# A change to a kernel

A Trainium2 kernel in Tile for eight cores. Each change is traced through the code before it is run; then its result is given, and at the end why.

## The inputs

From the reference program:

~~~python
D_MODEL = 1024
BATCH = 1
SEQ = 256
DEPTH = 2
GRID_W = 64
N_MEM = 256
HEAD_DIM = 64
NORM_EPS = 1e-6
MEM_HEADS = 4
MEM_DIM = MEM_HEADS * HEAD_DIM
MIX_DIM = D_MODEL - MEM_DIM
NA_HEADS = MIX_DIM // HEAD_DIM
NA_WIN_H = 8
NA_WIN_W = 16
NA_QBLK_W = 16
NA_KBLK_W = NA_QBLK_W + NA_WIN_W
NA_IN = 3 * MIX_DIM + MEM_DIM
GLA_HEADS = 4
GLA_DK = MIX_DIM // 2 // GLA_HEADS
GLA_DV = MIX_DIM // GLA_HEADS
GLA_GATE_RANK = 16
GLA_TAU = 16.0
GLA_CHUNK = 64
GLA_IN = 2 * GLA_HEADS * GLA_DK + 2 * MIX_DIM + 2 * GLA_GATE_RANK + MEM_DIM
N_GROUPS = 4
EXPERTS_PER_GROUP = 8
N_EXPERTS = N_GROUPS * EXPERTS_PER_GROUP
TOP_K = 2
EXPERT_FF = 512
MOE_BLOCK = 256
N_NA_LAYERS = (DEPTH + 1) // 2
N_GLA_LAYERS = DEPTH // 2
kernel_name = "hybrid_na_gla_hmoe_encoder"
_drawn_inputs = setup_float32
def setup_float32(seed: int = 0) -> dict:
    key = jax.random.key(0)
    ks = jax.random.split(key, 21)
    nrm = lambda k, shape, s: jax.random.normal(k, shape, jnp.float32) * s
    D = D_MODEL
    return {
        "x": nrm(ks[0], (BATCH, SEQ, D), 1.0),
        "mem": nrm(ks[1], (BATCH, N_MEM, D), 1.0),
        "mem_norm": 1.0 + nrm(ks[2], (D,), 0.02),
        "final_norm": 1.0 + nrm(ks[3], (D,), 0.02),
        "norm_mix": 1.0 + nrm(ks[4], (DEPTH, D), 0.02),
        "norm_ffn": 1.0 + nrm(ks[5], (DEPTH, D), 0.02),
        "w_mem_kv": nrm(ks[6], (DEPTH, D, 2 * MEM_DIM), D ** -0.5),
        "w_out": nrm(ks[7], (DEPTH, D, D), D ** -0.5),
        "na_w_in": nrm(ks[8], (N_NA_LAYERS, D, NA_IN), D ** -0.5),
        "na_rpb": nrm(ks[9], (N_NA_LAYERS, NA_HEADS, 2 * NA_WIN_H - 1, 2 * NA_WIN_W - 1), 0.1),
        "gla_w_in": nrm(ks[10], (N_GLA_LAYERS, D, GLA_IN), D ** -0.5),
        "gla_gate_up": nrm(ks[11], (N_GLA_LAYERS, 2, GLA_GATE_RANK, GLA_HEADS * GLA_DK), GLA_GATE_RANK ** -0.5),
        "gla_gate_bias": nrm(ks[12], (N_GLA_LAYERS, 2, GLA_HEADS * GLA_DK), 0.1),
        "gla_out_norm": 1.0 + nrm(ks[13], (N_GLA_LAYERS, GLA_DV), 0.02),
        "moe_w_group": nrm(ks[14], (DEPTH, D, N_GROUPS), D ** -0.5),
        "moe_b_group": nrm(ks[15], (DEPTH, N_GROUPS), 0.01),
        "moe_w_router": nrm(ks[16], (DEPTH, D, N_EXPERTS), D ** -0.5),
        "moe_b_router": nrm(ks[17], (DEPTH, N_EXPERTS), 0.01),
        "moe_w1": nrm(ks[18], (DEPTH, N_EXPERTS, D, EXPERT_FF), D ** -0.5),
        "moe_w3": nrm(ks[19], (DEPTH, N_EXPERTS, D, EXPERT_FF), D ** -0.5),
        "moe_w2": nrm(ks[20], (DEPTH, N_EXPERTS, EXPERT_FF, D), EXPERT_FF ** -0.5),
    }
def setup_float32(seed=0):
    import zlib
    import numpy as np
    out = dict(_drawn_inputs(seed))
    spreads = {}
    factors = {'mem_norm': 8.0,
     'final_norm': 27.043,
     'moe_b_group': 29.672,
     'na_rpb': 4.206,
     'gla_gate_up': 4.6,
     'gla_gate_bias': 8.0,
     'gla_out_norm': 31.44,
     'moe_b_router': 8.0,
     'norm_ffn': 2.672}
    for name, (base, spread) in spreads.items():
        noise = np.random.default_rng([zlib.crc32(name.encode()), seed]).standard_normal(out[name].shape)
        drawn = base * np.exp(spread * noise) if base else spread * noise
        out[name] = __import__('jax').numpy.asarray(drawn.astype(out[name].dtype))
    for name, factor in factors.items():
        out[name] = (out[name] * factor).astype(out[name].dtype)
    return out
def setup_inputs():
    return {k: jnp.asarray(v).astype(jnp.bfloat16) for k, v in setup_float32(0).items()}
~~~

## The kernel

This version passes the check below. Parts that the changes do not touch are left out, as marked.

~~~python
import numpy as np
from concourse import mybir
import concourse.bass as bass
A8 = ("core_a", "core_b", "hbm")
BF, F32, F16 = mybir.dt.bfloat16, mybir.dt.float32, mybir.dt.float16
AF = mybir.ActivationFunctionType
OP = mybir.AluOpType
X = mybir.AxisListType.X
G8 = [list(range(8))]
EPS = 1e-6
NEG = -30000.0
def input_shard_spec():
    return {
        "moe_w1": (None, A8, None, None),
        "moe_w3": (None, A8, None, None),
        "moe_w2": (None, A8, None, None),
        "w_out": (None, None, A8),
        "moe_w_group": (None, A8, None),
        "moe_w_router": (None, A8, None),
    }
def _consts():
    i = np.arange(128)
    ident = np.eye(128, dtype=np.float32)
    J = np.zeros((128, 128), np.float32)
# ... lines 25 to 30 left out
    maskrev = np.concatenate([m[::-1], m[::-1]], 0)
    maskrev = np.tile(maskrev, (1, 4))
    U = (i[:, None] < i[None, :]).astype(np.float32)
    ones = np.ones((128, 128), np.float32)
    iota = np.tile(np.arange(64, dtype=np.float32)[None, :] - 64.0, (128, 1))
    MU = np.ones((128, 2, 256), np.float32)
    ML = np.zeros((128, 2, 64), np.float32)
# ... lines 38 to 46 left out
    return a.astype(ml_dtypes.bfloat16), b.astype(ml_dtypes.bfloat16)
def kernel(tc, ins, outs):
    with tc.manual_schedule():
        _program(tc, ins, outs)
def _program(tc, ins, outs):
    nc = tc.nc
    V, S, P, T, SY = nc.vector, nc.scalar, nc.gpsimd, nc.tensor, nc.sync
    ET = mybir.EngineType
    SYNC = mybir.DependencyInfo(mybir.DependencyClass.Sync, mybir.DependencyReason.DATA)
# ... lines 56 to 58 left out
    with (
        tc.tile_pool(name="sb", bufs=1) as sb,
        tc.tile_pool(name="wt", bufs=4) as wt,
        tc.tile_pool(name="ps", bufs=8, space=bass.MemoryType.PSUM) as pp,
    ):
        def t(shape, dt, name, tag=None):
            return sb.tile(shape, dt, name=name, tag=tag or name)
        def ps(shape, dt, name):
            return pp.tile(shape, dt, name=name, tag="ps")
        x = t([128, 2, 1024], BF, "x")
        mem = t([128, 2, 1024], BF, "mem")
        src = t([128, 2, 1024], BF, "src", "sl")
        CA = t([128, 640], BF, "CA")
        CB = t([128, 960], BF, "CB")
        grow = t([40, 128], BF, "grow")
# ... lines 74 to 76 left out
        S.preload_act_table_set("natural_log_exp_and_others")
        S.dma_start(out=CA[:], in_=dca[:, :])
        SY.dma_start(out=x[:, 1], in_=xv[:, 1])
        S.dma_start(out=grow[0:16, :], in_=ins["norm_mix"][:].rearrange("l (k p) -> (l k) p", p=128))
        S.dma_start(out=grow[16:32, :], in_=ins["norm_ffn"][:].rearrange("l (k p) -> (l k) p", p=128))
        S.dma_start(out=grow[32:40, :], in_=ins["mem_norm"][:].rearrange("(k p) -> k p", p=128))
        pid = SY.partition_id()
        pidv = V.partition_id()
        pidp = P.partition_id()
        wq = t([128, 8, 128], BF, "wq")
        wkk = t([128, 8, 128], BF, "wkk")
        wv = t([128, 8, 128], BF, "wv")
# ... lines 89 to 103 left out
        rb = t([128, 2, 2, 160], BF, "rb")
# ... lines 105 to 116 left out
        P.dma_start(out=wrt[:, :, 0:4], in_=ins["moe_w_group"][:].rearrange("l p f -> p l f"))
        P.dma_start(out=wrt[:, :, 4:36], in_=ins["moe_w_router"][:].rearrange("l p f -> p l f"))
        rbias = t([128, 2, 36], BF, "rbias")
        P.dma_start(out=rbias[:, :, 0:4], in_=ins["moe_b_group"][:].unsqueeze(0).to_broadcast([128, 2, 4]))
        P.dma_start(out=rbias[:, :, 4:36], in_=ins["moe_b_router"][:].unsqueeze(0).to_broadcast([128, 2, 32]))
        ident = CA[:, 0:128]
        maskrev = CA[:, 384:640]
# ... lines 124 to 126 left out
        MU = CB[:, 320:832].rearrange("p (j i) -> p j i", j=2)
        ML = CB[:, 832:960].rearrange("p (j i) -> p j i", j=2)
        W1, W3, W2 = {}, {}, {}
        flight = []
        DEPTH = 4
        def wload(dst, src):
            d = SY.dma_start(out=dst, in_=src)
            if len(flight) >= DEPTH:
                tc.add_manual_dep(d.ins, flight[-DEPTH].name, SYNC, reason="bounded weight loads in flight")
            flight.append(d.ins)
        def load_pair(l, pr):
            es = (2 * pr, 2 * pr + 1)
            for nm, D in (("w1", W1), ("w3", W3)):
                for e in es:
                    D[l, e] = wt.tile([128, 8, 512], BF, name=nm)
# ... lines 142 to 144 left out
            for e in es:
                W2[l, e] = wt.tile([128, 4, 1024], BF, name="w2")
# ... lines 147 to 172 left out
        gub = t([32, 2, 96], BF, "gub")
        gu = t([32, 2, 96], F32, "gu")
        P.memset(gub[:], 0.0)
        P.dma_start(out=gub[0:16, 0, :], in_=ins["gla_gate_up"][0, 0, :, bass.ds(hdp * 96, 96)])
        P.dma_start(out=gub[16:32, 1, :], in_=ins["gla_gate_up"][0, 1, :, bass.ds(hdp * 96, 96)])
        gbb = t([1, 2, 96], BF, "gbb")
        P.dma_start(out=gbb[:], in_=ins["gla_gate_bias"][:, :, bass.ds(hdp * 96, 96)])
        onb = t([128, 96], BF, "onb")
        P.dma_start(out=onb[:], in_=ins["gla_out_norm"][:, bass.ds((pidp % 2) * 96, 96)].to_broadcast([128, 96]))
        fnb = t([128, 128], BF, "fnb")
        P.dma_start(out=fnb[:], in_=ins["final_norm"][bass.ds(pidp * 128, 128)].unsqueeze(0).to_broadcast([128, 128]))
        epst = t([128, 1], F32, "epst")
        V.memset(epst[:], EPS)
        onesf = t([128, 128], F32, "onesf")
        V.memset(onesf[:], 1.0)
        onesr = t([1, 256], BF, "onesr")
        V.memset(onesr[:], 1.0)
        identf = t([128, 128], F32, "identf")
        V.tensor_copy(identf[:], ident)
        gT_ps = ps([128, 40], BF, "gT_ps")
        T.transpose(gT_ps[:], grow[:], ident[0:40, 0:40])
        gT = t([128, 40], F32, "gT")
        V.tensor_copy(gT[:], gT_ps[:])
        gmix0, gffn, gmem = gT[:, 0:8], (gT[:, 16:24], gT[:, 24:32]), gT[:, 32:40]
        gsrc = t([128, 8], F32, "gsrc")
        hi6v = (pidv + 2) // 8
        V.tensor_copy(gsrc[:], gT[:, bass.ds(hi6v * 32, 8)])
        junk = t([128, 1024], F32, "junk")
        junkv = t([128, 1024], BF, "junkv", "Tbig0")
        junk2 = t([128, 256], F32, "junk2")
        ssq = t([128, 6], F32, "ssq")
        rs4 = t([128, 6], F32, "rs4")
        S.activation(junk[:], x[:, 0], AF.Square, accum_out=ssq[:, 0:1])
        def psq(a, i, j):
            V.scalar_tensor_tensor(junkv[:], a[:, i], 1.0, a[:, i], OP.mult, OP.mult, accum_out=ssq[:, j:j + 1])
        xh = t([128, 8, 256], F16, "xh")
        xl = t([128, 8, 256], F16, "xl")
        sh = t([128, 8, 256], F16, "sh")
        sl = t([128, 8, 256], F16, "Tyrecv")
        def rsqrt(dst, src, n):
            S.activation(dst, src, AF.Ln, bias=epst[:], scale=1.0 / n)
            S.activation(dst, dst, AF.Exp, scale=-0.5)
        def hilo(k2, a, g, hi, lo):
            xp = ps([128, 2, 256], F32, "xp")
            for kk in range(2):
                k = 2 * k2 + kk
                for i in range(2):
                    T.matmul(xp[:, kk, 128 * i:128 * i + 128], a[:, i, 128 * k:128 * k + 128], ident, start=True, stop=True)
            for kk in range(2):
                k = 2 * k2 + kk
                S.activation(hi[:, k], xp[:, kk], AF.Copy, scale=g[:, k:k + 1])
            for kk in range(2):
                k = 2 * k2 + kk
                V.scalar_tensor_tensor(lo[:, k], xp[:, kk], g[:, k:k + 1], hi[:, k], OP.mult, OP.subtract)
        for k2 in range(4):
            hilo(k2, x, gmix0, xh, xl)
        S.activation(junk[:], x[:, 1], AF.Square, accum_out=ssq[:, 1:2])
        for k2 in range(4):
            hilo(k2, src, gsrc, sh, sl)
        S.activation(junk[:], src[:, 0], AF.Square, accum_out=ssq[:, 2:3])
# ... lines 233 to 235 left out
        rss = rs4[:, 2:4]
# ... lines 237 to 242 left out
        for k in range(8):
            T.matmul(k_ps[:], wkk[:, k], sh[:, k], start=(k == 0), stop=False)
            T.matmul(k_ps[:], wkk[:, k], sl[:, k], start=False, stop=(k == 7))
        def bcrow(cols, name):
            p = ps([128, 256], F32, name + "_ps")
            for i in range(2):
                T.matmul(p[:, 128 * i:128 * i + 128], cols[:, i:i + 1].to_broadcast([128, 128]), identf[:], start=True, stop=True)
            return p
        Js = t([128, 128], BF, "Js")
        V.tensor_copy(Js[:], CA[:, bass.ds(hi6v * 128 + 128, 128)])
        bias = t([128, 2, 2, 256], BF, "bias", "bias")
        for h in range(2):
            for qt in range(2):
                r0 = rb[:, h, qt, 0:157]
                win = bass.AP(r0.tensor, r0.offset, [list(r0.ap[0]), [31, 4], [1, 64]])
                V.tensor_tensor(bias[:, h, qt].rearrange("p (a b) -> p a b", a=4), win,
                                maskrev.rearrange("p (a b) -> p a b", a=4), OP.add)
        bcs_ps = bcrow(rss, "bcs")
        bcx_ps = bcrow(rsx, "bcx")
        qT = t([128, 256], F32, "qT")
        kT = t([128, 256], F32, "kT")
# ... lines 264 to 266 left out
        v0 = t([128, 2, 128], F16, "v0")
# ... lines 268 to 271 left out
        ident16 = t([128, 128], F16, "ident16")
# ... lines 273 to 276 left out
            for qt in range(2):
                T.matmul(s_ps[h][:, qt], qT[hh, 128 * qt:128 * qt + 128], kT[hh, :], start=True, stop=False)
                T.matmul(s_ps[h][:, qt], Js[:], bias[:, h, qt], start=False, stop=True)
        v_ps = ps([128, 2, 128], F32, "v_ps")
        for i in range(2):
            for k in range(8):
                T.matmul(v_ps[:, i], sh[:, k, 128 * i:128 * i + 128], wv[:, k], start=(k == 0), stop=False)
                T.matmul(v_ps[:, i], sl[:, k, 128 * i:128 * i + 128], wv[:, k], start=False, stop=(k == 7))
        nm = [t([128, 2], F32, f"nm{h}") for h in range(2)]
        sm = [t([128, 2], F32, f"sm{h}") for h in range(2)]
        pr_ = [t([128, 2, 256], F32, f"pr{h}") for h in range(2)]
# ... lines 288 to 291 left out
        for h in range(2):
            for qt in range(2):
                S.activation(pr_[h][:, qt], s_ps[h][:, qt], AF.Exp, bias=nm[h][:, qt:qt + 1], accum_out=sm[h][:, qt:qt + 1])
            S.activation(v0[:, h], v_ps[:, h], AF.Copy, scale=rss[:, h:h + 1])
        def norm_transpose(h):
            V.reciprocal(sm[h][:], sm[h][:])
            for qt in range(2):
                V.tensor_scalar(p16[h][:, qt], pr_[h][:, qt], sm[h][:, qt:qt + 1], None, OP.mult)
            tp = [ps([128, 256], F16, "tp") for kt in range(2)]
            for kt in range(2):
                for qt in range(2):
                    T.transpose(tp[kt][:, 128 * qt:128 * qt + 128], p16[h][:, qt, 128 * kt:128 * kt + 128], ident16[:])
            S.copy(pt[h][:, 0], tp[0][:])
            V.tensor_copy(pt[h][:, 1], tp[1][:])
        o_ps = ps([128, 256], F32, "o_ps")
        def pv(h):
            hh = slice(64 * h, 64 * h + 64)
            for kt in range(2):
                T.matmul(o_ps[hh, :], v0[:, kt, hh], pt[h][:, kt], start=(kt == 0), stop=(kt == 1))
        norm_transpose(0)
        pv(0)
        norm_transpose(1)
        pv(1)
        att0 = t([128, 256], F16, "att0")
        V.tensor_copy(att0[:], o_ps[:])
        def allgather(dst, src, pat="R p f -> S p R f"):
            with tc.collective(replica_groups=G8, shared_outs=[dst[:]], sems=1) as cc:
                inc = cc.remote_dma_broadcast_einops(dst[:], src[:], remote_sem=cc.sems[0], repeat=pat)
                cc.wait_inc(cc.sems[0], inc, acquire=[dst[:]])
        def alltoall(dst, src):
            with tc.collective(replica_groups=G8, shared_outs=[dst[:]], sems=1) as cc:
                inc = cc.remote_dma_broadcast_einops(dst[:], src[:], remote_sem=cc.sems[0], rearrange="R p S f -> S p R f")
                cc.wait_inc(cc.sems[0], inc, acquire=[dst[:]])
        att_all = t([128, 8, 256], F16, "att_all0", "sl")
        allgather(att_all, att0)
        xs = t([128, 2, 128], BF, "xs")
        V.tensor_copy(xs[:], x[:, :, bass.ds(pidv * 128, 128)])
        gslf = t([128, 4], F32, "gslf")
# ... lines 330 to 335 left out
        mT = t([128, 8, 256], F16, "mT", "xh")
        def mixer_tail(l, att_all, wo, res, resT):
            pT = ps([128, 256], F32, "pT")
            if l == 0:
                for i in range(2):
                    T.matmul(pT[:, 128 * i:128 * i + 128], xs[:, i], ident, start=(i == 0), stop=False, skip_group_check=True)
            for c in range(8):
                T.matmul(pT[:], wo[:, c], att_all[:, c], start=(l == 1 and c == 0), stop=(c == 7), skip_group_check=True)
            x1T = t([128, 256], F32, f"x1T{l}", "x1T0")
            sq = t([128, 256], F32, f"sq{l}", "Tsq")
            if l == 0:
                S.copy(x1T[:], pT[:])
                S.activation(sq[:], pT[:], AF.Square)
            else:
                V.tensor_tensor(x1T[:], pT[:], resT[:], OP.add)
                S.activation(sq[:], x1T[:], AF.Square)
            pN = ps([128, 2, 128], F32, "pN")
            for i in range(2):
                if l == 0:
                    T.matmul(pN[:, i], ident, xs[:, i], start=True, stop=False)
                for c in range(8):
                    T.matmul(pN[:, i], att_all[:, c, 128 * i:128 * i + 128], wo[:, c], start=(l == 1 and c == 0), stop=(c == 7))
                if i == 0:
                    lp = ps([128, 2, 37], F32, "lp")
                    for j in range(2):
                        T.matmul(lp[:, j, 0:36], x1T[:, 128 * j:128 * j + 128], gwr[:, l], start=True, stop=True)
                    for j in range(2):
                        T.matmul(lp[:, j, 36:37], sq[:, 128 * j:128 * j + 128], onesf[:, 0:1], start=True, stop=True)
                    pay = t([128, 2, 37], F32, f"pay{l}", "Tpay")
                    V.tensor_copy(pay[:], lp[:])
            x1 = t([128, 2, 128], F32, f"x1_{l}")
            x1h = t([128, 2, 128], F16, f"x1h{l}", "Tx1h")
            if l == 0:
                S.copy(x1h[:], pN[:])
                V.tensor_copy(x1[:], pN[:])
            else:
                V.tensor_tensor(x1[:], pN[:], res[:], OP.add)
                S.copy(x1h[:], x1[:])
            pall = t([128, 8, 74], F32, f"pall{l}", "Tpall")
            xall = t([128, 8, 256], F16, f"xall{l}", "sh")
            with tc.collective(replica_groups=G8, shared_outs=[pall[:], xall[:]], sems=2) as cc:
                i0 = cc.remote_dma_broadcast_einops(pall[:], pay[:].rearrange("p a b -> p (a b)"), remote_sem=cc.sems[0], repeat="R p f -> S p R f")
                i1 = cc.remote_dma_broadcast_einops(xall[:], x1h[:].rearrange("p a b -> p (a b)"), remote_sem=cc.sems[1], repeat="R p f -> S p R f")
                cc.wait_inc(cc.sems[0], i0, acquire=[pall[:]])
                cc.wait_inc(cc.sems[1], i1, acquire=[xall[:]])
            return x1, x1T, pall, xall
        def route(l, pall):
            lg = t([128, 2, 37], F32, f"lg{l}", "Tlg")
            V.tensor_reduce(lg[:].rearrange("p a b -> p (a b)"), pall[:].rearrange("p r c -> p c r"), X, OP.add)
            rst = t([128, 2], F32, f"rst{l}", "Trst")
            rsqrt(rst[:], lg[:, :, 36], 1024)
            L = t([128, 2, 36], F32, f"L{l}", "TL")
            for i in range(2):
                V.scalar_tensor_tensor(L[:, i], lg[:, i, 0:36], rst[:, i:i + 1], rbias[:, l], OP.mult, OP.add)
            gl, el = L[:, :, 0:4], L[:, :, 4:36]
# ... lines 391 to 437 left out
        def experts(l, Sx, rg, cm, pf, xall):
# ... lines 439 to 448 left out
                        S.activation(xg[:, k], gp[:, kk], AF.Copy, scale=gffn[l][:, k:k + 1])
                    else:
                        V.tensor_scalar(xg[:, k], gp[:, kk], gffn[l][:, k:k + 1], None, OP.mult)
            svp = ps([128, 2, 5], F32, "svp")
            for pr in range(2):
                for i in range(2):
                    T.matmul(svp[:, pr], Sx[:, i, 128 * pr:128 * pr + 128], rg[:, i], start=(i == 0), stop=(i == 1))
            wp = ps([128, 2, 256], F16, "wp")
            for pr in range(2):
                for i in range(2):
                    T.transpose(wp[:, pr, 128 * i:128 * i + 128], Sx[:, i, 128 * pr:128 * pr + 128], ident16[:])
            sv = t([128, 2, 2], F32, f"sv{l}", "Tsv")
            V.tensor_copy(sv[:, :, 0], svp[:, :, 0])
            for pr in range(2):
                for j in range(2):
                    V.tensor_copy(sv[64 * j:64 * j + 64, pr, 1:2], svp[64 * j:64 * j + 64, pr, 1 + 2 * pr + j:2 + 2 * pr + j])
            wg = t([128, 2, 256], F16, f"wg{l}", "Twg")
            V.tensor_copy(wg[:], wp[:])
            over = nc.values_load(cm[0:1, 0:1], engines=[ET.PE, ET.Activation, ET.DVE, ET.SP], min_val=0, max_val=256,
                                  skip_runtime_bounds_check_because="a count of the 256 tokens")
            ysb = t([128, 2, 1024], F16, f"ysb{l}", "junk")
            cps = {}
            a1 = t([128, 512], F32, f"a1{l}", "Ta1")
            a2 = t([128, 512], F16, f"a2{l}", "Ta2")
            aT = t([128, 4, 128], F16, f"aT{l}", "TaT")
            for pr in range(2):
                es = (2 * pr, 2 * pr + 1)
                h1 = ps([128, 512], F32, "h1")
                h3 = ps([128, 512], F32, "h3")
                for dst, W in ((h1, W1), (h3, W3)):
                    for k in range(8):
                        for j, e in enumerate(es):
                            T.matmul(dst[64 * j:64 * j + 64, :], xg[:, k, 64 * e:64 * e + 64], W[l, e][:, k], start=(k == 0), stop=(k == 7))
                rsl, gsl_ = sv[:, pr, 0:1], sv[:, pr, 1:2]
                S.activation(a1[:], h1[:], AF.Silu, scale=rsl)
                for hh in range(2):
                    ap_ = ps([128, 2, 128], F16, "ap_")
                    c0 = slice(256 * hh, 256 * hh + 256)
                    V.scalar_tensor_tensor(a2[:, c0], h3[:, c0], rsl, a1[:, c0], OP.mult, OP.mult)
                    for f in (2 * hh, 2 * hh + 1):
                        T.transpose(ap_[:, f % 2], a2[:, 128 * f:128 * f + 128], ident16[:])
                    S.copy(aT[:, 2 * hh:2 * hh + 2], ap_[:])
                yys = [ps([128, 512], F32, "yy") for n in range(2)]
                for n in range(2):
                    yy = yys[n]
                    for f in range(4):
                        for j, e in enumerate(es):
                            T.matmul(yy[64 * j:64 * j + 64, :], aT[:, f, 64 * j:64 * j + 64], W2[l, e][:, f, 512 * n:512 * n + 512], start=(f == 0), stop=(f == 3))
                for n in range(2):
                    yy = yys[n]
                    if n == 0:
                        V.tensor_scalar(ysb[:, pr, 0:512], yy[:], gsl_, None, OP.mult)
                    else:
                        S.activation(ysb[:, pr, 512:1024], yy[:], AF.Copy, scale=gsl_)
                    for i in range(2):
                        if pr == 0:
                            cps[i, n] = ps([128, 512], F32, "cp")
                        T.matmul(cps[i, n][:], wg[:, pr, 128 * i:128 * i + 128], ysb[:, pr, 512 * n:512 * n + 512], start=(pr == 0), stop=(pr == 1))
            ysend = t([128, 8, 256], F16, f"ysend{l}", "x")
            for n in range(2):
                for i in range(2):
                    dst = ysend[:, 4 * n:4 * n + 4, 128 * i:128 * i + 128]
# ... lines 511 to 518 left out
            with tc.If(over > 64):
                for b in (64, 192):
                    for e in range(4):
# ... lines 522 to 530 left out
                        svp = ps([128, 5], F32, "svp")
# ... lines 532 to 534 left out
                        h1 = ps([128, 512], F32, "h1")
                        h3 = ps([128, 512], F32, "h3")
                        for dst, nm_ in ((h1, "moe_w1"), (h3, "moe_w3")):
                            for hh in range(2):
                                SY.dma_start(out=fw[:], in_=ins[nm_][l, e, 512 * hh:512 * hh + 512].rearrange("(k p) f -> p k f", p=128))
                                for k in range(4):
                                    T.matmul(dst[:], xg[:, 4 * hh + k, 0:128], fw[:, k], start=(hh == 0 and k == 0), stop=(hh == 1 and k == 3))
                        S.activation(a1[:], h1[:], AF.Silu, scale=svx[:, 0:1])
                        V.scalar_tensor_tensor(a2[:], h3[:], svx[:, 0:1], a1[:], OP.mult, OP.mult)
                        ap_ = ps([128, 4, 128], F16, "ap_")
                        for f in range(4):
                            T.transpose(ap_[:, f], a2[:, 128 * f:128 * f + 128], ident16[:])
                        V.tensor_copy(aT[:], ap_[:])
                        wp = ps([128, 256], F16, "wp")
# ... lines 549 to 553 left out
                            yy = ps([128, 512], F32, "yy")
# ... lines 555 to 564 left out
            alltoall(yrecv, ysend)
            return yrecv
        x1, x1T, pall, xall = mixer_tail(0, att_all, wo0, None, None)
        for i in range(2):
            S.activation(junk[:], mem[:, i], AF.Square, accum_out=ssq[:, 4 + i:5 + i])
        mT = t([128, 8, 256], F16, "mT", "xh")
        for k2 in range(4):
            xp = ps([128, 2, 256], F32, "xp")
# ... lines 573 to 575 left out
                    T.matmul(xp[:, kk, 128 * i:128 * i + 128], mem[:, i, 128 * k:128 * k + 128], ident, start=True, stop=True)
            for kk in range(2):
                k = 2 * k2 + kk
                V.tensor_scalar(mT[:, k], xp[:, kk], gmem[:, k:k + 1], None, OP.mult)
        rt = route(0, pall)
        yrecv = experts(0, *rt, xall)
        rsqrt(rsm, ssq[:, 4:6], 1024)
        bcm_ps = bcrow(rsm, "bcm")
        S.copy(bcm[0:64], bcm_ps[0:64])
        mk_ps = ps([128, 256], F32, "mk_ps")
        for k in range(8):
# ... lines 587 to 593 left out
        mv = t([128, 2, 32], F16, "mv")
        for i in range(2):
            V.tensor_scalar(mv[:, i], mv_ps[:, i], rsm[:, i:i + 1], None, OP.mult)
        V.tensor_copy(gu[:], gub[:])
        x2T = t([128, 256], F32, "x2T", "qT")
        yT = ps([128, 256], F32, "yT")
        for i in range(2):
            for r in range(8):
                T.matmul(yT[:, 128 * i:128 * i + 128], yrecv[:, r, 128 * i:128 * i + 128], ident16[:], start=(r == 0), stop=(r == 7))
        V.tensor_tensor(x2T[:], yT[:], x1T[:], OP.add)
        pay2 = t([128, 130], F32, "pay2", "Tpay")
        sq2 = t([128, 256], F32, "sq2", "Tsq")
        S.activation(sq2[:], x2T[:], AF.Square)
        V.tensor_scalar(pay2[:].bitcast(F16)[:, 0:256], x2T[:], gslf[:, 2:3], None, OP.mult)
        s2 = ps([128, 2], F32, "s2")
        for i in range(2):
            T.matmul(s2[:, i:i + 1], sq2[:, 128 * i:128 * i + 128], onesf[:, 0:1], start=True, stop=True)
        V.tensor_copy(pay2[:, 128:130], s2[:])
        hall = t([128, 8, 130], F32, "hall", "sh")
        allgather(hall, pay2)
        yn = ps([128, 2, 128], F32, "yn")
        for r in range(8):
            T.matmul(yn[:].rearrange("p a b -> p (a b)"), ident16[:], yrecv[:, r], start=(r == 0), stop=(r == 7))
        x2 = t([128, 2, 128], F32, "x2", "kT")
        V.tensor_tensor(x2[:], yn[:], x1[:], OP.add)
        hT = [hall[:].bitcast(F16)[:, k, 0:256] for k in range(8)]
        s1 = t([128, 2], F32, "s1")
        V.tensor_reduce(s1[:], hall[:][:, :, 128:130].rearrange("p r i -> p i r"), X, OP.add)
# ... lines 622 to 630 left out
        V.tensor_tensor(rtok[:], r_ps[:], rs1[:].unsqueeze(2).to_broadcast([128, 2, 32]), OP.mult)
        def projT(cols, m, name):
            p = ps([128, 256], F32, name)
            for k in range(8):
                T.matmul(p[0:m], wl[:, k, cols:cols + m], hT[k], start=(k == 0), stop=(k == 7))
            return p
# ... lines 637 to 662 left out
        for qt in range(2):
# ... lines 664 to 672 left out
        C = t([96, 514], F32, "C")
        V.memset(C[:, 257:258], 0.0)
        V.tensor_copy(k1[:], gk_ps[0:96])
        def cview(off, dims):
            a = C[:]
            return bass.AP(a.tensor, a.offset + off, [list(a.ap[0])] + [list(z) for z in dims])
        def c4(ap):
            return ap.rearrange("p (a b) -> p a b", b=64)
        nref = t([96, 2, 3], F32, "nref")
        D = t([96, 2, 256], F32, "D", "Tbig2")
        DK = t([96, 2, 192], F32, "DK", "Tbig3")
        EQ = t([96, 2, 256], F32, "EQ", "junk")
        EK = t([96, 2, 256], F32, "EK", "xl")
# ... lines 686 to 701 left out
        def stv(d, J):
            w = sq_[d, J].stop - sq_[d, J].start
            return st[:, d, so_[d, J]:so_[d, J] + w]
        def half(ch):
            return slice(64 * (ch % 2), 64 * (ch % 2) + 64)
# ... lines 707 to 741 left out
        AT = t([128, 2, 256], F16, "AT")
# ... lines 743 to 747 left out
        for qt in range(2):
# ... lines 749 to 763 left out
        for qt in range(2):
# ... lines 765 to 785 left out
        att_all = t([128, 8, 256], F16, "att_all1", "sl")
        allgather(att_all, att1)
        x3, x3T, pall, xall = mixer_tail(1, att_all, wo1, x2, x2T)
        rt = route(1, pall)
        yrecv = experts(1, *rt, xall)
        yn = ps([128, 2, 128], F32, "yn")
        for r in range(8):
            T.matmul(yn[:].rearrange("p a b -> p (a b)"), ident16[:], yrecv[:, r], start=(r == 0), stop=(r == 7))
        x4 = t([128, 2, 128], F32, "x4", "kT")
        V.tensor_tensor(x4[:], yn[:], x3[:], OP.add)
        pay4 = t([128, 130], F32, "pay4", "Tpay")
        for i in range(2):
            S.activation(junk2[:, 128 * i:128 * i + 128], x4[:, i], AF.Square, accum_out=pay4[:][:, 128 + i:129 + i])
        V.tensor_tensor(pay4[:].bitcast(F16)[:, 0:256].rearrange("p (a b) -> p a b", a=2), x4[:],
                        fnb[:].unsqueeze(1).to_broadcast([128, 2, 128]), OP.mult)
        fall = t([128, 8, 130], F32, "fall", "sh")
        allgather(fall, pay4)
# ... lines 803 to 810 left out
        S.dma_start(out=outs[0][0, 128:256, :], in_=ob[:, 1])
~~~

## The check

Each version is built for the chip and then run in the instruction-level simulator with its race detector on. The run must end, and the outputs must be finite and agree with the reference within bounds. A version can fail by a data race, a semaphore race, a deadlock, NaN or inf, wrong values, a read of memory that it has not written, or a refusal by the build. The simulator fills memory that was never written with NaN and refuses most reads of bytes that still belong to an earlier tile. Tile gives a tile its slot at its first write; tiles of one tag take their slots in the order in which the code first writes them, while other ready work may be reordered; a deadlock over slots is found when the kernel is built.

## Change 1, to the kernel above

~~~diff
--- before.py
+++ after.py
@@ -65,6 +65,12 @@
             return sb.tile(shape, dt, name=name, tag=tag or name)
         def ps(shape, dt, name):
             return pp.tile(shape, dt, name=name, tag="ps")
+        wz = t([128, 512], BF, "wz")
+        V.memset(wz[:], 0.0)
+        def warm(n):
+            w = ps([128, 512], F32, "w")
+            for _ in range(n):
+                T.matmul(w[:], wz[:, 0:128], wz[:], start=True, stop=True)
         x = t([128, 2, 1024], BF, "x")
         mem = t([128, 2, 1024], BF, "mem")
         src = t([128, 2, 1024], BF, "src", "sl")
@@ -77,9 +83,9 @@
         S.preload_act_table_set("natural_log_exp_and_others")
         S.dma_start(out=CA[:], in_=dca[:, :])
         SY.dma_start(out=x[:, 1], in_=xv[:, 1])
-        S.dma_start(out=grow[0:16, :], in_=ins["norm_mix"][:].rearrange("l (k p) -> (l k) p", p=128))
-        S.dma_start(out=grow[16:32, :], in_=ins["norm_ffn"][:].rearrange("l (k p) -> (l k) p", p=128))
-        S.dma_start(out=grow[32:40, :], in_=ins["mem_norm"][:].rearrange("(k p) -> k p", p=128))
+        P.dma_start(out=grow[0:16, :], in_=ins["norm_mix"][:].rearrange("l (k p) -> (l k) p", p=128))
+        P.dma_start(out=grow[16:32, :], in_=ins["norm_ffn"][:].rearrange("l (k p) -> (l k) p", p=128))
+        P.dma_start(out=grow[32:40, :], in_=ins["mem_norm"][:].rearrange("(k p) -> k p", p=128))
         pid = SY.partition_id()
         pidv = V.partition_id()
         pidp = P.partition_id()
@@ -189,6 +195,7 @@
         V.memset(onesr[:], 1.0)
         identf = t([128, 128], F32, "identf")
         V.tensor_copy(identf[:], ident)
+        warm(7)
         gT_ps = ps([128, 40], BF, "gT_ps")
         T.transpose(gT_ps[:], grow[:], ident[0:40, 0:40])
         gT = t([128, 40], F32, "gT")
@@ -226,6 +233,16 @@
                 V.scalar_tensor_tensor(lo[:, k], xp[:, kk], g[:, k:k + 1], hi[:, k], OP.mult, OP.subtract)
         for k2 in range(4):
             hilo(k2, x, gmix0, xh, xl)
+            if k2 == 2:
+                Js = t([128, 128], BF, "Js")
+                V.tensor_copy(Js[:], CA[:, bass.ds(hi6v * 128 + 128, 128)])
+                bias = t([128, 2, 2, 256], BF, "bias", "bias")
+                for h in range(2):
+                    for qt in range(2):
+                        r0 = rb[:, h, qt, 0:157]
+                        win = bass.AP(r0.tensor, r0.offset, [list(r0.ap[0]), [31, 4], [1, 64]])
+                        V.tensor_tensor(bias[:, h, qt].rearrange("p (a b) -> p a b", a=4), win,
+                                        maskrev.rearrange("p (a b) -> p a b", a=4), OP.add)
         S.activation(junk[:], x[:, 1], AF.Square, accum_out=ssq[:, 1:2])
         for k2 in range(4):
             hilo(k2, src, gsrc, sh, sl)
@@ -243,20 +260,17 @@
         for k in range(8):
             T.matmul(k_ps[:], wkk[:, k], sh[:, k], start=(k == 0), stop=False)
             T.matmul(k_ps[:], wkk[:, k], sl[:, k], start=False, stop=(k == 7))
+        v_ps = [ps([128, 128], F32, "v_ps") for i in range(2)]
+        def v_proj(i):
+            for k in range(8):
+                T.matmul(v_ps[i][:], sh[:, k, 128 * i:128 * i + 128], wv[:, k], start=(k == 0), stop=False)
+                T.matmul(v_ps[i][:], sl[:, k, 128 * i:128 * i + 128], wv[:, k], start=False, stop=(k == 7))
+        v_proj(0)
         def bcrow(cols, name):
             p = ps([128, 256], F32, name + "_ps")
             for i in range(2):
                 T.matmul(p[:, 128 * i:128 * i + 128], cols[:, i:i + 1].to_broadcast([128, 128]), identf[:], start=True, stop=True)
             return p
-        Js = t([128, 128], BF, "Js")
-        V.tensor_copy(Js[:], CA[:, bass.ds(hi6v * 128 + 128, 128)])
-        bias = t([128, 2, 2, 256], BF, "bias", "bias")
-        for h in range(2):
-            for qt in range(2):
-                r0 = rb[:, h, qt, 0:157]
-                win = bass.AP(r0.tensor, r0.offset, [list(r0.ap[0]), [31, 4], [1, 64]])
-                V.tensor_tensor(bias[:, h, qt].rearrange("p (a b) -> p a b", a=4), win,
-                                maskrev.rearrange("p (a b) -> p a b", a=4), OP.add)
         bcs_ps = bcrow(rss, "bcs")
         bcx_ps = bcrow(rsx, "bcx")
         qT = t([128, 256], F32, "qT")
@@ -277,11 +291,7 @@
             for qt in range(2):
                 T.matmul(s_ps[h][:, qt], qT[hh, 128 * qt:128 * qt + 128], kT[hh, :], start=True, stop=False)
                 T.matmul(s_ps[h][:, qt], Js[:], bias[:, h, qt], start=False, stop=True)
-        v_ps = ps([128, 2, 128], F32, "v_ps")
-        for i in range(2):
-            for k in range(8):
-                T.matmul(v_ps[:, i], sh[:, k, 128 * i:128 * i + 128], wv[:, k], start=(k == 0), stop=False)
-                T.matmul(v_ps[:, i], sl[:, k, 128 * i:128 * i + 128], wv[:, k], start=False, stop=(k == 7))
+        v_proj(1)
         nm = [t([128, 2], F32, f"nm{h}") for h in range(2)]
         sm = [t([128, 2], F32, f"sm{h}") for h in range(2)]
         pr_ = [t([128, 2, 256], F32, f"pr{h}") for h in range(2)]
@@ -292,7 +302,7 @@
         for h in range(2):
             for qt in range(2):
                 S.activation(pr_[h][:, qt], s_ps[h][:, qt], AF.Exp, bias=nm[h][:, qt:qt + 1], accum_out=sm[h][:, qt:qt + 1])
-            S.activation(v0[:, h], v_ps[:, h], AF.Copy, scale=rss[:, h:h + 1])
+            S.activation(v0[:, h], v_ps[h][:], AF.Copy, scale=rss[:, h:h + 1])
         def norm_transpose(h):
             V.reciprocal(sm[h][:], sm[h][:])
             for qt in range(2):
@@ -313,7 +323,7 @@
         norm_transpose(1)
         pv(1)
         att0 = t([128, 256], F16, "att0")
-        V.tensor_copy(att0[:], o_ps[:])
+        S.copy(att0[:], o_ps[:])
         def allgather(dst, src, pat="R p f -> S p R f"):
             with tc.collective(replica_groups=G8, shared_outs=[dst[:]], sems=1) as cc:
                 inc = cc.remote_dma_broadcast_einops(dst[:], src[:], remote_sem=cc.sems[0], repeat=pat)
@@ -336,25 +346,24 @@
         mT = t([128, 8, 256], F16, "mT", "xh")
         def mixer_tail(l, att_all, wo, res, resT):
             pT = ps([128, 256], F32, "pT")
+            pN = ps([128, 2, 128], F32, "pN")
             if l == 0:
                 for i in range(2):
                     T.matmul(pT[:, 128 * i:128 * i + 128], xs[:, i], ident, start=(i == 0), stop=False, skip_group_check=True)
+                T.matmul(pN[:].rearrange("p a b -> p (a b)"), ident, xs[:].rearrange("p a b -> p (a b)"), start=True, stop=False, skip_group_check=True)
+            else:
+                T.matmul(pT[:], identf[:], resT[:], start=True, stop=False, skip_group_check=True)
+                T.matmul(pN[:].rearrange("p a b -> p (a b)"), identf[:], res[:].rearrange("p a b -> p (a b)"), start=True, stop=False, skip_group_check=True)
+            warm(6)
             for c in range(8):
-                T.matmul(pT[:], wo[:, c], att_all[:, c], start=(l == 1 and c == 0), stop=(c == 7), skip_group_check=True)
+                T.matmul(pT[:], wo[:, c], att_all[:, c], start=False, stop=(c == 7), skip_group_check=True)
             x1T = t([128, 256], F32, f"x1T{l}", "x1T0")
             sq = t([128, 256], F32, f"sq{l}", "Tsq")
-            if l == 0:
-                S.copy(x1T[:], pT[:])
-                S.activation(sq[:], pT[:], AF.Square)
-            else:
-                V.tensor_tensor(x1T[:], pT[:], resT[:], OP.add)
-                S.activation(sq[:], x1T[:], AF.Square)
-            pN = ps([128, 2, 128], F32, "pN")
+            S.copy(x1T[:], pT[:])
+            S.activation(sq[:], pT[:], AF.Square)
             for i in range(2):
-                if l == 0:
-                    T.matmul(pN[:, i], ident, xs[:, i], start=True, stop=False)
                 for c in range(8):
-                    T.matmul(pN[:, i], att_all[:, c, 128 * i:128 * i + 128], wo[:, c], start=(l == 1 and c == 0), stop=(c == 7))
+                    T.matmul(pN[:, i], att_all[:, c, 128 * i:128 * i + 128], wo[:, c], start=False, stop=(c == 7), skip_group_check=True)
                 if i == 0:
                     lp = ps([128, 2, 37], F32, "lp")
                     for j in range(2):
@@ -365,12 +374,8 @@
                     V.tensor_copy(pay[:], lp[:])
             x1 = t([128, 2, 128], F32, f"x1_{l}")
             x1h = t([128, 2, 128], F16, f"x1h{l}", "Tx1h")
-            if l == 0:
-                S.copy(x1h[:], pN[:])
-                V.tensor_copy(x1[:], pN[:])
-            else:
-                V.tensor_tensor(x1[:], pN[:], res[:], OP.add)
-                S.copy(x1h[:], x1[:])
+            S.copy(x1h[:], pN[:])
+            V.tensor_copy(x1[:], pN[:])
             pall = t([128, 8, 74], F32, f"pall{l}", "Tpall")
             xall = t([128, 8, 256], F16, f"xall{l}", "sh")
             with tc.collective(replica_groups=G8, shared_outs=[pall[:], xall[:]], sems=2) as cc:
@@ -381,9 +386,11 @@
             return x1, x1T, pall, xall
         def route(l, pall):
             lg = t([128, 2, 37], F32, f"lg{l}", "Tlg")
-            V.tensor_reduce(lg[:].rearrange("p a b -> p (a b)"), pall[:].rearrange("p r c -> p c r"), X, OP.add)
+            pv4 = pall[:].rearrange("p r (i c) -> p i c r", i=2)
             rst = t([128, 2], F32, f"rst{l}", "Trst")
+            V.tensor_reduce(lg[:, :, 36], pv4[:, :, 36], X, OP.add)
             rsqrt(rst[:], lg[:, :, 36], 1024)
+            V.tensor_reduce(lg[:, :, 0:36], pv4[:, :, 0:36], X, OP.add)
             L = t([128, 2, 36], F32, f"L{l}", "TL")
             for i in range(2):
                 V.scalar_tensor_tensor(L[:, i], lg[:, i, 0:36], rst[:, i:i + 1], rbias[:, l], OP.mult, OP.add)
@@ -449,61 +456,77 @@
                         S.activation(xg[:, k], gp[:, kk], AF.Copy, scale=gffn[l][:, k:k + 1])
                     else:
                         V.tensor_scalar(xg[:, k], gp[:, kk], gffn[l][:, k:k + 1], None, OP.mult)
-            svp = ps([128, 2, 5], F32, "svp")
-            for pr in range(2):
-                for i in range(2):
-                    T.matmul(svp[:, pr], Sx[:, i, 128 * pr:128 * pr + 128], rg[:, i], start=(i == 0), stop=(i == 1))
-            wp = ps([128, 2, 256], F16, "wp")
-            for pr in range(2):
-                for i in range(2):
-                    T.transpose(wp[:, pr, 128 * i:128 * i + 128], Sx[:, i, 128 * pr:128 * pr + 128], ident16[:])
-            sv = t([128, 2, 2], F32, f"sv{l}", "Tsv")
-            V.tensor_copy(sv[:, :, 0], svp[:, :, 0])
-            for pr in range(2):
-                for j in range(2):
-                    V.tensor_copy(sv[64 * j:64 * j + 64, pr, 1:2], svp[64 * j:64 * j + 64, pr, 1 + 2 * pr + j:2 + 2 * pr + j])
-            wg = t([128, 2, 256], F16, f"wg{l}", "Twg")
-            V.tensor_copy(wg[:], wp[:])
             over = nc.values_load(cm[0:1, 0:1], engines=[ET.PE, ET.Activation, ET.DVE, ET.SP], min_val=0, max_val=256,
                                   skip_runtime_bounds_check_because="a count of the 256 tokens")
             ysb = t([128, 2, 1024], F16, f"ysb{l}", "junk")
             cps = {}
-            a1 = t([128, 512], F32, f"a1{l}", "Ta1")
+            a1 = [t([128, 512], F32, f"a1{l}{p_}", f"Ta1{p_}") for p_ in range(2)]
             a2 = t([128, 512], F16, f"a2{l}", "Ta2")
             aT = t([128, 4, 128], F16, f"aT{l}", "TaT")
-            for pr in range(2):
+            sv = t([128, 2, 2], F32, f"sv{l}", "Tsv")
+            wg = t([128, 2, 256], F16, f"wg{l}", "Twg")
+            hps, yps = {}, {}
+            def slots():
+                svp = ps([128, 2, 5], F32, "svp")
+                for pr in range(2):
+                    for i in range(2):
+                        T.matmul(svp[:, pr], Sx[:, i, 128 * pr:128 * pr + 128], rg[:, i], start=(i == 0), stop=(i == 1))
+                wp = ps([128, 2, 256], F16, "wp")
+                for pr in range(2):
+                    for i in range(2):
+                        T.transpose(wp[:, pr, 128 * i:128 * i + 128], Sx[:, i, 128 * pr:128 * pr + 128], ident16[:])
+                V.tensor_copy(sv[:, :, 0], svp[:, :, 0])
+                for pr in range(2):
+                    for j in range(2):
+                        V.tensor_copy(sv[64 * j:64 * j + 64, pr, 1:2], svp[64 * j:64 * j + 64, pr, 1 + 2 * pr + j:2 + 2 * pr + j])
+                V.tensor_copy(wg[:], wp[:])
+            def up(pr, which):
                 es = (2 * pr, 2 * pr + 1)
-                h1 = ps([128, 512], F32, "h1")
-                h3 = ps([128, 512], F32, "h3")
-                for dst, W in ((h1, W1), (h3, W3)):
-                    for k in range(8):
-                        for j, e in enumerate(es):
-                            T.matmul(dst[64 * j:64 * j + 64, :], xg[:, k, 64 * e:64 * e + 64], W[l, e][:, k], start=(k == 0), stop=(k == 7))
-                rsl, gsl_ = sv[:, pr, 0:1], sv[:, pr, 1:2]
-                S.activation(a1[:], h1[:], AF.Silu, scale=rsl)
+                dst = hps[pr, which] = ps([128, 512], F32, "h")
+                W = W1 if which == 1 else W3
+                for k in range(8):
+                    for j, e in enumerate(es):
+                        T.matmul(dst[64 * j:64 * j + 64, :], xg[:, k, 64 * e:64 * e + 64], W[l, e][:, k], start=(k == 0), stop=(k == 7))
+            def act(pr):
                 for hh in range(2):
                     ap_ = ps([128, 2, 128], F16, "ap_")
                     c0 = slice(256 * hh, 256 * hh + 256)
-                    V.scalar_tensor_tensor(a2[:, c0], h3[:, c0], rsl, a1[:, c0], OP.mult, OP.mult)
+                    V.scalar_tensor_tensor(a2[:, c0], hps[pr, 3][:, c0], sv[:, pr, 0:1], a1[pr][:, c0], OP.mult, OP.mult)
                     for f in (2 * hh, 2 * hh + 1):
                         T.transpose(ap_[:, f % 2], a2[:, 128 * f:128 * f + 128], ident16[:])
                     S.copy(aT[:, 2 * hh:2 * hh + 2], ap_[:])
-                yys = [ps([128, 512], F32, "yy") for n in range(2)]
+            def down(pr):
+                es = (2 * pr, 2 * pr + 1)
                 for n in range(2):
-                    yy = yys[n]
+                    yy = yps[n] = ps([128, 512], F32, "yy")
                     for f in range(4):
                         for j, e in enumerate(es):
                             T.matmul(yy[64 * j:64 * j + 64, :], aT[:, f, 64 * j:64 * j + 64], W2[l, e][:, f, 512 * n:512 * n + 512], start=(f == 0), stop=(f == 3))
+                    if n == 0:
+                        V.tensor_scalar(ysb[:, pr, 0:512], yy[:], sv[:, pr, 1:2], None, OP.mult)
+                    else:
+                        S.activation(ysb[:, pr, 512:1024], yy[:], AF.Copy, scale=sv[:, pr, 1:2])
+            def comb(pr):
                 for n in range(2):
-                    yy = yys[n]
-                    if n == 0:
-                        V.tensor_scalar(ysb[:, pr, 0:512], yy[:], gsl_, None, OP.mult)
-                    else:
-                        S.activation(ysb[:, pr, 512:1024], yy[:], AF.Copy, scale=gsl_)
                     for i in range(2):
                         if pr == 0:
                             cps[i, n] = ps([128, 512], F32, "cp")
                         T.matmul(cps[i, n][:], wg[:, pr, 128 * i:128 * i + 128], ysb[:, pr, 512 * n:512 * n + 512], start=(pr == 0), stop=(pr == 1))
+            def silu(pr):
+                S.activation(a1[pr][:], hps[pr, 1][:], AF.Silu, scale=sv[:, pr, 0:1])
+            up(0, 1)
+            slots()
+            silu(0)
+            up(0, 3)
+            up(1, 1)
+            act(0)
+            silu(1)
+            down(0)
+            up(1, 3)
+            comb(0)
+            act(1)
+            down(1)
+            comb(1)
             ysend = t([128, 8, 256], F16, f"ysend{l}", "x")
             for n in range(2):
                 for i in range(2):
@@ -539,8 +562,8 @@
                                 SY.dma_start(out=fw[:], in_=ins[nm_][l, e, 512 * hh:512 * hh + 512].rearrange("(k p) f -> p k f", p=128))
                                 for k in range(4):
                                     T.matmul(dst[:], xg[:, 4 * hh + k, 0:128], fw[:, k], start=(hh == 0 and k == 0), stop=(hh == 1 and k == 3))
-                        S.activation(a1[:], h1[:], AF.Silu, scale=svx[:, 0:1])
-                        V.scalar_tensor_tensor(a2[:], h3[:], svx[:, 0:1], a1[:], OP.mult, OP.mult)
+                        S.activation(a1[0][:], h1[:], AF.Silu, scale=svx[:, 0:1])
+                        V.scalar_tensor_tensor(a2[:], h3[:], svx[:, 0:1], a1[0][:], OP.mult, OP.mult)
                         ap_ = ps([128, 4, 128], F16, "ap_")
                         for f in range(4):
                             T.transpose(ap_[:, f], a2[:, 128 * f:128 * f + 128], ident16[:])
@@ -565,8 +588,6 @@
             alltoall(yrecv, ysend)
             return yrecv
         x1, x1T, pall, xall = mixer_tail(0, att_all, wo0, None, None)
-        for i in range(2):
-            S.activation(junk[:], mem[:, i], AF.Square, accum_out=ssq[:, 4 + i:5 + i])
         mT = t([128, 8, 256], F16, "mT", "xh")
         for k2 in range(4):
             xp = ps([128, 2, 256], F32, "xp")
@@ -576,10 +597,41 @@
                     T.matmul(xp[:, kk, 128 * i:128 * i + 128], mem[:, i, 128 * k:128 * k + 128], ident, start=True, stop=True)
             for kk in range(2):
                 k = 2 * k2 + kk
-                V.tensor_scalar(mT[:, k], xp[:, kk], gmem[:, k:k + 1], None, OP.mult)
+                if k2 % 2 == 0:
+                    V.tensor_scalar(mT[:, k], xp[:, kk], gmem[:, k:k + 1], None, OP.mult)
+                else:
+                    S.activation(mT[:, k], xp[:, kk], AF.Copy, scale=gmem[:, k:k + 1])
+        warm(7)
         rt = route(0, pall)
         yrecv = experts(0, *rt, xall)
+        jm = t([128, 1024], BF, "jm", "Tbig2")
+        for i in range(2):
+            S.activation(jm[:], mem[:, i], AF.Square, accum_out=ssq[:, 4 + i:5 + i])
         rsqrt(rsm, ssq[:, 4:6], 1024)
+        V.tensor_copy(gu[:], gub[:])
+        x2T = t([128, 256], F32, "x2T", "qT")
+        yT = ps([128, 256], F32, "yT")
+        T.matmul(yT[:], identf[:], x1T[:], start=True, stop=False, skip_group_check=True)
+        warm(6)
+        for i in range(2):
+            for r in range(8):
+                T.matmul(yT[:, 128 * i:128 * i + 128], yrecv[:, r, 128 * i:128 * i + 128], ident16[:], start=False, stop=(r == 7), skip_group_check=True)
+        pay2 = t([128, 130], F32, "pay2", "Tpay")
+        sq2 = t([128, 256], F32, "sq2", "Tsq")
+        S.activation(sq2[:], yT[:], AF.Square)
+        V.tensor_scalar(pay2[:].bitcast(F16)[:, 0:256], yT[:], gslf[:, 2:3], None, OP.mult)
+        s2 = ps([128, 2], F32, "s2")
+        for i in range(2):
+            T.matmul(s2[:, i:i + 1], sq2[:, 128 * i:128 * i + 128], onesf[:, 0:1], start=True, stop=True)
+        V.tensor_copy(pay2[:, 128:130], s2[:])
+        hall = t([128, 8, 130], F32, "hall", "sh")
+        allgather(hall, pay2)
+        yn = ps([128, 2, 128], F32, "yn")
+        for r in range(8):
+            T.matmul(yn[:].rearrange("p a b -> p (a b)"), ident16[:], yrecv[:, r], start=(r == 0), stop=(r == 7))
+        V.tensor_copy(x2T[:], yT[:])
+        x2 = t([128, 2, 128], F32, "x2", "kT")
+        V.tensor_tensor(x2[:], yn[:], x1[:], OP.add)
         bcm_ps = bcrow(rsm, "bcm")
         S.copy(bcm[0:64], bcm_ps[0:64])
         mk_ps = ps([128, 256], F32, "mk_ps")
@@ -594,28 +646,6 @@
         mv = t([128, 2, 32], F16, "mv")
         for i in range(2):
             V.tensor_scalar(mv[:, i], mv_ps[:, i], rsm[:, i:i + 1], None, OP.mult)
-        V.tensor_copy(gu[:], gub[:])
-        x2T = t([128, 256], F32, "x2T", "qT")
-        yT = ps([128, 256], F32, "yT")
-        for i in range(2):
-            for r in range(8):
-                T.matmul(yT[:, 128 * i:128 * i + 128], yrecv[:, r, 128 * i:128 * i + 128], ident16[:], start=(r == 0), stop=(r == 7))
-        V.tensor_tensor(x2T[:], yT[:], x1T[:], OP.add)
-        pay2 = t([128, 130], F32, "pay2", "Tpay")
-        sq2 = t([128, 256], F32, "sq2", "Tsq")
-        S.activation(sq2[:], x2T[:], AF.Square)
-        V.tensor_scalar(pay2[:].bitcast(F16)[:, 0:256], x2T[:], gslf[:, 2:3], None, OP.mult)
-        s2 = ps([128, 2], F32, "s2")
-        for i in range(2):
-            T.matmul(s2[:, i:i + 1], sq2[:, 128 * i:128 * i + 128], onesf[:, 0:1], start=True, stop=True)
-        V.tensor_copy(pay2[:, 128:130], s2[:])
-        hall = t([128, 8, 130], F32, "hall", "sh")
-        allgather(hall, pay2)
-        yn = ps([128, 2, 128], F32, "yn")
-        for r in range(8):
-            T.matmul(yn[:].rearrange("p a b -> p (a b)"), ident16[:], yrecv[:, r], start=(r == 0), stop=(r == 7))
-        x2 = t([128, 2, 128], F32, "x2", "kT")
-        V.tensor_tensor(x2[:], yn[:], x1[:], OP.add)
         hT = [hall[:].bitcast(F16)[:, k, 0:256] for k in range(8)]
         s1 = t([128, 2], F32, "s1")
         V.tensor_reduce(s1[:], hall[:][:, :, 128:130].rearrange("p r i -> p i r"), X, OP.add)
@@ -788,15 +818,15 @@
         x3, x3T, pall, xall = mixer_tail(1, att_all, wo1, x2, x2T)
         rt = route(1, pall)
         yrecv = experts(1, *rt, xall)
-        yn = ps([128, 2, 128], F32, "yn")
+        yn = ps([128, 256], F32, "yn")
+        T.matmul(yn[:], identf[:], x3[:].rearrange("p a b -> p (a b)"), start=True, stop=False)
+        warm(6)
         for r in range(8):
-            T.matmul(yn[:].rearrange("p a b -> p (a b)"), ident16[:], yrecv[:, r], start=(r == 0), stop=(r == 7))
-        x4 = t([128, 2, 128], F32, "x4", "kT")
-        V.tensor_tensor(x4[:], yn[:], x3[:], OP.add)
+            T.matmul(yn[:], ident16[:], yrecv[:, r], start=False, stop=(r == 7))
         pay4 = t([128, 130], F32, "pay4", "Tpay")
         for i in range(2):
-            S.activation(junk2[:, 128 * i:128 * i + 128], x4[:, i], AF.Square, accum_out=pay4[:][:, 128 + i:129 + i])
-        V.tensor_tensor(pay4[:].bitcast(F16)[:, 0:256].rearrange("p (a b) -> p a b", a=2), x4[:],
+            S.activation(junk2[:, 128 * i:128 * i + 128], yn[:, 128 * i:128 * i + 128], AF.Square, accum_out=pay4[:][:, 128 + i:129 + i])
+        V.tensor_tensor(pay4[:].bitcast(F16)[:, 0:256].rearrange("p (a b) -> p a b", a=2), yn[:].rearrange("p (a b) -> p a b", a=2),
                         fnb[:].unsqueeze(1).to_broadcast([128, 2, 128]), OP.mult)
         fall = t([128, 8, 130], F32, "fall", "sh")
         allgather(fall, pay4)
~~~

### Trace

1. Hunks in order.
- Adds `wz` (bf16, 1024 B per partition) and `warm(n)`, a PSUM tile `w` of tag "ps".
- Moves the three `grow` loads to the Pool queue; adds `warm(7)` before `gT_ps`.
- Moves `Js` and `bias` into the x `hilo` loop at k2 == 2.
- Splits `v_ps` into two banks, with `v_proj(0)` early.
- Moves the `att0` copy to ScalarE.
- `mixer_tail` puts the residual in PSUM by identity matmul.
- `route` splits its reduce.
- `experts` is reordered, with two `a1` tiles; the fallback uses `a1[0]`.
- The `mem` squares move after `experts`, into `jm`, tag "Tbig2"; half of the `mT` copies go to ScalarE.
- The layer-0 tail moves before the mem projections, with the residual folded into `yT`.
- The last `yn` takes x3; `x4` goes.

2. `warm`. `V.memset(wz[:], 0.0)` covers all 512 columns before the first matmul. Operands are [128,128] and [128,512] bf16; the output is 512 fp32, exactly one 2 KiB bank. Each matmul has `start=True, stop=True`. All writers of `w` are on TensorE and nothing reads it, so its slot frees after its last matmul. No NaN can come from it.

3. `grow`. Rows 0:16, 16:32 and 32:40 are still all written before `T.transpose(gT_ps[:], grow[:], ...)`. They are plain bf16 copies with no cast, legal on the Pool queue. Tile puts the wait on the transpose. Closed.

4. `bias` moved. Does anything it reads come later? `maskrev` and `CA` are defined before, `hi6v` too, and `rb` is made at line 104, its loads in left-out lines before this point. The inner loops bind `h`, `qt`, `r0`, `win`, not `k2`. VectorE merely waits there for `rb`. The first use of `Js` and `bias` is in the score matmuls, later. Closed.

5. `v_ps`. Both tiles are named early, but a slot is given at first write. `v_proj(0)` reads `sh`, `sl`, `wv`, written as for `k_ps`. i = 0 runs 16 matmuls, start at k = 0 of `sh`, stop at k = 7 of `sl`; i = 1 the same in another bank. Printed order of first writes after k: v0, bcs, bcx, s0, s1, v1. Even with q and k that is eight. The `tp` tiles then need the slots of tiles whose readers (`qT`, `kT`) are needed by the scores already issued. `v0[:, h]` reads `v_ps[h][:]`, the right half. `o_ps` to ScalarE is a legal PSUM read. No cycle.

6. `mixer_tail`, l = 0. `pT` i = 0 starts and clears the bank; i = 1 finds clear bits and overwrites columns 128:256; eight c matmuls add. `pN` gets ident^T · xs over 256 columns with start, then i = 0 and i = 1 add eight each with `start=False`. The Trainium skill's PSUM page says a matmul without first_mm adds where the bit is set: all 256 columns are set. Intervening `w` and `lp` own other banks, so no other start clears these bits.

7. l = 1. `identf` and `resT` are both fp32, N = 256. Is an fp32 matmul beside a 16-bit one in a group legal? The score group already has fp32 `qT`/`kT` followed by bf16 `Js`/`bias` in one bank; each instruction has matched operand widths. `resT` is `x2T`, in column layout like `pT`; `res` is `x2`, like `pN`. Identity gives the same value. `sq` from `pT` equals the square of the sum. `x1T` for l = 1 takes tag "x1T0" after the layer-0 readers, including the new `yT` matmul. ScalarE and VectorE both read `pN`; Tile serializes same-bank accesses by two engines.

8. `route`. `pv4` is [128, 2, 37, 8] from 74 = 2·37. Column 36 reduces [128,2,8] to [128,2]; columns 0:36 reduce [128,2,36,8] to [128,2,36]. ScalarE reads column 36 while VectorE writes the others: disjoint bytes, or at worst an added wait. `L` reads 0:36 after the second reduce. Closed.

9. `experts`, slots. First writes run: h(0,1), svp, wp, h(0,3), h(1,1), ap, ap, yy, yy, h(1,3), cp×4, ap, ap, yy, yy. In rotation from 0: second yy on 0 after `silu(0)`; h(1,3) on 1 after the `sv` copies; cps on 2, 3, 4, 5 after the `wg` copy, `act(0)`, `silu(1)` and the first ap copy; aps on 6 and 7; last yys on 0 and 1, the latter after `act(1)` reads h(1,3). Every release is issued earlier than the write that needs it. Peak living tiles stay below eight. No deadlock found.

10. `experts`, data. `slots()` writes `sv` and `wg` before `silu(0)` and `comb(0)`. `a1[0]` and `a1[1]` are separate, so `silu(1)` cannot overwrite what `act(0)` reads. `act(1)` rewrites `a2` after the first transposes and `aT` after `down(0)`; Tile tracks both. `comb(0)` starts four banks, `comb(1)` adds with `start=False`; no other tile has those banks. `W` selection: which 1 gives W1, 3 gives W3. Layer-0 weights occupy four slots per tag, so changed consumption needs no layer-1 load. Hidden fallback lines might name `pr` or `a1`; these are left out.

11. `mem` squares. Is `mem` still held after `experts`? Its tag is "mem"; no printed tile shares it, but tiles of `experts` and `route` are partly left out, so the tag of `xg` cannot be seen. `jm` is 2048 B, equal to `D` of the same tag, and `D` is first written later. `ssq[:, 4:6]` is written just before `rsqrt(rsm, ...)`. No printed conflict.

12. Layer-0 tail. `yT` starts with x1T over 256 columns, then 16 adds. `sq2` and `pay2` read `yT` directly, same numbers. `x2T` is written from `yT` after `yn`, before its layer-1 use. `hall` in "sh" follows the readers of `xall`. `mT` in "xh" survives until `mk_ps`; nothing printed takes that tag meanwhile. The mem projection inputs `rsm`, `bcm` and `mT` are ready by their new place.

13. Last tail. `yn` starts with x3 and adds r = 0..7, stop at 7. The squares fill `pay4` columns 128 and 129; the product has one PSUM input and the SBUF `fnb`. Removed `x4` has no printed reader. Closed.

14. Space: growth is 1024 B for `wz` and 2048 B for the second `a1`; the total cannot be formed.

15. Weighing: no printed line yields a fault. The riskiest new access is the late read of `mem[:, i]`, held by the tile's own tag "mem", which no printed tile shares; next is `cps` held across `act(1)`, closed by the release list of step 9. Left-out tags and the unsummed space are the remaining doubt. The forecast is a pass.

Verdict before the run: it passes the check (chance of passing: 80 in 100).

### Result

The version passed the check.

## Why change 1 passed

A near version read memory that it had not written, or went out of bounds:

~~~text
concourse.bass_interp.WorkerFailure: Worker process crashed during simulation: 1 (exit code 1), 2 (exit code 1), 3 (exit code 1), 4 (exit code 1), 5 (exit code 1), 6 (exit code 1), 7 (exit code 1), 8 (exit code 1)
Worker 1 raised RuntimeError: Attempt to read data for sbuf tensor sv0_760 (id: 122) accessed memory that's uninitialized
(The other workers' errors are in this exception's `raised`, and on stderr.)
~~~

From that version to this one:

~~~diff
--- before.py
+++ after.py
@@ -488,6 +488,4 @@
                     for j, e in enumerate(es):
                         T.matmul(dst[64 * j:64 * j + 64, :], xg[:, k, 64 * e:64 * e + 64], W[l, e][:, k], start=(k == 0), stop=(k == 7))
-                if which == 1:
-                    S.activation(a1[pr][:], dst[:], AF.Silu, scale=sv[:, pr, 0:1])
             def act(pr):
                 for hh in range(2):
@@ -515,9 +513,13 @@
                             cps[i, n] = ps([128, 512], F32, "cp")
                         T.matmul(cps[i, n][:], wg[:, pr, 128 * i:128 * i + 128], ysb[:, pr, 512 * n:512 * n + 512], start=(pr == 0), stop=(pr == 1))
+            def silu(pr):
+                S.activation(a1[pr][:], hps[pr, 1][:], AF.Silu, scale=sv[:, pr, 0:1])
             up(0, 1)
             slots()
+            silu(0)
             up(0, 3)
             up(1, 1)
             act(0)
+            silu(1)
             down(0)
             up(1, 3)
~~~

The place where the near version broke is `sv` in `experts`: ScalarE uses it as the scale of the gate activation, but `slots()` fills it. The printed order is `up(0, 1)`, `slots()`, `silu(0)`. In `slots()` the copies into `sv[:, :, 0]` and into the two 64-row halves of `sv[..., pr, 1:2]` precede `silu(0)`, so Tile sees a write-then-read and orders ScalarE after VectorE.

In the near version `up` itself issued `S.activation(a1[pr][:], dst[:], AF.Silu, scale=sv[:, pr, 0:1])` when `which == 1`. The call `up(0, 1)` then read `sv[:, 0, 0:1]` before `slots()` had written anything. With no earlier write in the code there is nothing to wait for, and the message names `sv0_760`, that is `f"sv{l}"` with l = 0, as uninitialized. The second such call, `up(1, 1)`, already came after `slots()`, so only pair 0 was at fault. The original kernel also filled `sv` before its first Silu.

The rule, that for most reads, an activation's per-partition scale included, a tile's bytes need a writer earlier in the code than their first reader, comes from the message and the check's description. What the near version would read on a chip is not run.

The trace in hindsight. Step 10 decided it: "`slots()` writes `sv` and `wg` before `silu(0)` and `comb(0)`". Step 15 ranks the late `mem[:, i]` read and `cps` as riskiest and passes over `sv`, the place where a near version broke. Recounted: step 9's 18 PSUM tiles land on the slots it lists under its assumed rotation, and step 11's 2048 B for both `jm` and `D` is right. Steps 4, 11 and 12 rest partly on left-out lines (the `rb` loads, tags in `route` and `experts`, the mem projections), and step 14 left the space total open. The pass settles these doubts for the build and the simulator, not for the chip.

To carry over. When a fused evacuation is hoisted next to its matmul, or a setup block moves into a later-called function, check that every operand, the per-partition scale included, is written in the code before the first call that reads it.
